# A change to a kernel

A Trainium2 kernel in Tile. Each change is traced through the code before it is run; then its result is given, and at the end why.

## The inputs

From the reference program:

~~~python
D_MODEL = 1024
BATCH = 1
SEQ = 512
DEPTH = 2
N_MIXERS = 2
EPS = 1e-6
A_EXPAND = 2
A_WIDTH = A_EXPAND * D_MODEL
A_CHUNK = 128
A_HEADS = 16
A_HEAD_DIM = A_WIDTH // A_HEADS
B_GROUPS = ((128, 1), (512, 4), (2048, 16))
B_N_GROUPS = len(B_GROUPS)
B_HEADS = 16
B_HEAD_DIM = 64
B_WIDTH = B_HEADS * B_HEAD_DIM
B_QKV = B_N_GROUPS * 3 * B_WIDTH
B_TOTAL_HEADS = B_N_GROUPS * B_HEADS
REL_BUCKETS = 32
REL_EXACT = 8
REL_MAX_DISTANCE = 1024
N_A_LAYERS = (DEPTH + 1) // 2
N_B_LAYERS = DEPTH // 2
NEG_INF = -1e30
N_MEM = 256
N_A_LAYERS_2 = DEPTH // 2
N_B_LAYERS_2 = DEPTH - N_A_LAYERS_2
QBLOCK = 128
TOK_HEADS = 12
HEAD_DIM = 64
MEM_HEADS = 4
MEM_HEAD_DIM = 64
TOK_WIDTH = TOK_HEADS * HEAD_DIM
MEM_WIDTH = MEM_HEADS * MEM_HEAD_DIM
MIX_WIDTH = TOK_WIDTH + MEM_WIDTH
MLA_Q_RANK = 256
MLA_KV_RANK = 128
MLA_NOPE = 64
MLA_ROPE = 32
MLA_V = HEAD_DIM
ROPE_THETA = 10000.0
MLA_IN = MLA_Q_RANK + MLA_KV_RANK + MLA_ROPE + MEM_WIDTH
NSA_GROUPS = 2
NSA_BRANCHES = 3
def setup_inputs(seed=0):
    out = dict(first_inputs(seed))
    for name, value in second_inputs(seed + 1).items():
        if name != "x":
            out[name + "_2"] = value
    return out
def setup_inputs(seed=0):
    import zlib
    import numpy as np
    out = dict(_drawn_inputs(seed))
    spreads = {}
    factors = {'mla_q_norm_g_2': 8.0,
     'mla_kv_norm_g_2': 8.0,
     'cmp_pos_2': 5.051,
     'cmp_b1_2': 28.338,
     'mem_2': 2.824,
     'w_mem_kv_2': 2.788}
    for name, (base, spread) in spreads.items():
        noise = np.random.default_rng([zlib.crc32(name.encode()), seed]).standard_normal(out[name].shape)
        drawn = base * np.exp(spread * noise) if base else spread * noise
        out[name] = __import__('jax').numpy.asarray(drawn.astype(out[name].dtype))
    for name, factor in factors.items():
        out[name] = (out[name] * factor).astype(out[name].dtype)
    return out
~~~

## The kernel

This version passes the check below. Parts that the changes do not touch are left out, as marked.

~~~python
import math
from contextlib import ExitStack
import numpy as np
import concourse.bass as bass
import concourse.tile as tile
from concourse import mybir
from concourse._compat import with_exitstack
from concourse.masks import make_identity
F32 = mybir.dt.float32
F32R = mybir.dt.float32r
I32 = mybir.dt.int32
AF = mybir.ActivationFunctionType
ALU = mybir.AluOpType
AX = mybir.AxisListType
NEG = -1e30
ALPHA = 4.0 ** 0.25
VL = 896
FF = 2816
NFC = FF // 128
@with_exitstack
def tile_model(ctx: ExitStack, tc: tile.TileContext, a: dict, out: bass.AP, upto: int = 99):
    nc = tc.nc
    cp = ctx.enter_context(tc.tile_pool(name="cp", bufs=1))
    wp = ctx.enter_context(tc.tile_pool(name="wp", bufs=4))
    sp = ctx.enter_context(tc.tile_pool(name="sp", bufs=1))
    pp = ctx.enter_context(tc.tile_pool(name="pp", bufs=2, space=bass.MemoryType.PSUM))
    dp = ctx.enter_context(tc.tile_pool(name="dp", bufs=1, space=bass.MemoryType.DRAM))
    seq = [0]
    pend = []
    def flush():
        while pend:
            pend.pop(0)()
    def nm(s):
        seq[0] += 1
        return f"{s}_{seq[0]}"
    def slab(shape, dt=F32, n="s4"):
        return sp.tile(list(shape), dt, tag="s4", bufs=26, name=nm(n))
    def pslab(shape, dt=F32, n="p4"):
        return sp.tile(list(shape), dt, tag="p4", bufs=11, name=nm(n))
    def t2(shape=(128, 512), dt=F32, n="t2"):
        return sp.tile(list(shape), dt, tag="t2", bufs=8, name=nm(n))
    def sm(shape=(128, 16), dt=F32, n="sm"):
        return sp.tile(list(shape), dt, tag="sm", bufs=16, name=nm(n))
    def ps(tag):
        return pp.tile([128, 512], F32, tag=tag, name=nm(tag))
    def f(t):
        return t.bitcast(F32)
    mm = nc.tensor.matmul
    act = nc.scalar.activation
    tt = nc.vector.tensor_tensor
    ts = nc.vector.tensor_scalar
    stt = nc.vector.scalar_tensor_tensor
    ident = cp.tile([128, 128], F32, name="ident")
    make_identity(nc, ident)
    flip = [0]
    def evac(dst, src, scale=None):
        flip[0] ^= 1
        if flip[0]:
            act(dst, src, AF.Copy, scale=1.0 if scale is None else scale)
        elif scale is None:
            nc.vector.tensor_copy(dst, src)
        else:
            ts(dst, src, scale, None, ALU.mult)
    def split(dst_hi, dst_lo, src):
        act(dst_hi, src, AF.Copy)
        tt(dst_lo, src, f(dst_hi), ALU.subtract)
    def wblk(src, n=1024, late=False):
        raw = wp.tile([128, 1024], F32, tag="wr", bufs=2, name=nm("wr"))[:, :n]
        if late:
            hi, lo = (pslab([128, 1024], F32R, "wt")[:, :n] for _ in range(2))
        else:
            hi, lo = (wp.tile([128, 1024], F32R, tag=g, name=nm(g))[:, :n] for g in ("wh", "wl"))
        nc.sync.dma_start(raw, src)
        act(hi, raw, AF.Copy)
        tt(lo, raw, f(hi), ALU.subtract)
        return hi, lo
    def rsqrt(v, n):
        t = sm((128, n), n="rt")
        r = sm((128, n), n="rr")
        y = sm((128, n), n="ry")
        ts(t.bitcast(I32), v.bitcast(I32), 1, None, ALU.logical_shift_right)
        ts(r.bitcast(I32), t.bitcast(I32), -1, 0x5F3759DF, ALU.mult, ALU.add)
        ts(y, v, -0.5, None, ALU.mult)
        for _ in range(3):
            if n == 1:
                stt(t, r, r, y, ALU.mult, ALU.mult)
            else:
                tt(t, r, r, ALU.mult)
                tt(t, t, y, ALU.mult)
            stt(r, t, 1.5, r, ALU.add, ALU.mult)
        return r
    def bcast(src, n=1024, pool=None):
        t = (pool or slab)([128, 1024], n="bc")[:, :n]
        nc.gpsimd.dma_start(t, src.partition_broadcast(128))
        return t
    class XT:
        def __init__(self, nk, ncol=512):
            per = 1024 // ncol
            self.per, self.ncol, self.nk = per, ncol, nk
            self.h = [slab([128, per, ncol], F32R, "xh") for _ in range(nk // per)]
            self.l = [slab([128, per, ncol], F32R, "xl") for _ in range(nk // per)]
        def __call__(self, k):
            j, r = divmod(k, self.per)
            return self.h[j][:, r, :], self.l[j][:, r, :]
        def fill(self, t, src):
            per = self.per
            for j in range(self.nk // 4):
                p = ps("pc" if j % 2 == 0 else "pd")
                for c in range(4):
                    nc.tensor.transpose(p[:, 128 * c : 128 * c + 128], src[:, 128 * (4 * j + c) : 128 * (4 * j + c) + 128], ident)
                pv = p.rearrange("p (c q) -> p c q", c=4)
                for c in range(0, 4, per):
                    i = (4 * j + c) // per
                    split(self.h[i][:, :, 128 * t : 128 * t + 128], self.l[i][:, :, 128 * t : 128 * t + 128], pv[:, c : c + per])
    class YT:
        def __init__(self, nk, np4=0, claim=False):
            self.np4 = np4
            self.s = {}
            if claim:
                for k in range(nk):
                    self.slot(k)
                    nc.gpsimd.tensor_copy(self.s[k][0:1, 0, 0:2], ident[0:1, 0:2])
        def slot(self, k):
            if k not in self.s:
                self.s[k] = (pslab if k < self.np4 else slab)([128, 2, 512], F32R, "yt")
            s = self.s[k]
            return s[:, 0, :], s[:, 1, :]
        def __call__(self, k):
            return self.slot(k)
    def passes(A, B):
        return ((A[0], B[0]), (A[0], B[1]), (A[1], B[0]))
    def tproj(p, w, xT, nk=8, c0=0, c1=512, wcol=128, m=128):
        n, last = 0, 3 * nk - 1
        for k in range(nk):
            wk = tuple(v[:, k * wcol : k * wcol + m] for v in w)
            xk = tuple(v[:, c0:c1] for v in xT(k))
            for l, r in passes(wk, xk):
                mm(p[:m, c0:c1], l, r, start=n == 0, stop=n == last)
                n += 1
    def nproj(yT, nk, wsrc, consume, tail=4):
        nb = nk // 2
        tail = min(tail, nb)
        for half in range(2):
            tags = ("pc", "pc", "pd", "pd") if half == 0 else ("pa", "pa", "pb", "pb")
            acc = [ps(tags[t]) for t in range(4)]
            def step(w, b, t):
                for kk in range(2):
                    k = 2 * b + kk
                    yk = tuple(v[:, 128 * t : 128 * t + 128] for v in yT(k))
                    wk = tuple(v[:, 512 * kk : 512 * kk + 512] for v in w)
                    for i, (l, r) in enumerate(passes(yk, wk)):
                        mm(acc[t], l, r, start=k == 0 and i == 0, stop=k == nk - 1 and i == 2)
            nt = tail if half == 1 else 0
            for b in range(nb - nt):
                w = wblk(wsrc[half, b])
                for t in range(4):
                    step(w, b, t)
            if nt:
                ws = [wblk(wsrc[half, b], late=True) for b in range(nb - nt, nb)]
            for t in range(4):
                if nt:
                    for i, b in enumerate(range(nb - nt, nb)):
                        step(ws[i], b, t)
                flush()
                consume(half, t, acc[t])
    X = [None] * 4
    def new_x():
        for t in range(4):
            X[t] = slab([128, 1024], n="x")
    new_x()
    def dump():
        for t in range(4):
            nc.sync.dma_start(out[0, 128 * t : 128 * t + 128, :], X[t])
    def sumsq(src, n):
        s = sm((128, 1), n="ss")
        j = t2((128, n), n="junk")
        act(j, src, AF.Square, accum_out=s)
        return s
    def pre_norm(t, g, hT):
        s = sm((128, 2), n="ss2")
        for h in range(2):
            j = t2(n="junk")
            act(j, X[t][:, 512 * h : 512 * h + 512], AF.Square, accum_out=s[:, h : h + 1])
        v = sm((128, 1), n="v")
        tt(v, s[:, 0:1], s[:, 1:2], ALU.add)
        ts(v, v, 1.0 / 1024, 1e-6, ALU.mult, ALU.add)
        r = rsqrt(v, 1)
        h_ = pslab([128, 1024], n="h")
        stt(h_, X[t], r, g, ALU.mult, ALU.mult)
        pend.append(lambda: hT.fill(t, h_))
    rb = cp.tile([32, 48], F32, name="rb")
    nc.gpsimd.dma_start(rb, a["rel_bias"])
    vrep = dp.tile([16, 128, VL], F32, name="vrep")
    def make_bias():
# ... lines 195 to 200 left out
            p = ps("pd")
            mm(p[:16, :n], rb[:, 16 * g : 16 * g + 16], oh[:, o : o + n], start=True, stop=True)
            tt(vec[:, o : o + n], p[:16, :n], msk[:, o : o + n], ALU.add)
        vd = dp.tile([16, VL], F32, name="vd")
# ... lines 205 to 209 left out
    def mem_load():
        ms = [pslab([128, 1024], n="mem") for _ in range(2)]
        for t in range(2):
            nc.sync.dma_start(ms[t], a["mem"][128 * t : 128 * t + 128, :])
        return ms
    def mem_T(ms):
        mT = XT(8, 256)
        for t in range(2):
            mT.fill(t, ms[t])
        return mT
    def mem_kv(L, mT):
        kd = dp.tile([128, 2, 256], F32, name=f"memk{L}")
        vd = dp.tile([128, 2, 256], F32, name=f"memv{L}")
# ... lines 223 to 225 left out
            p = ps("pa")
# ... lines 227 to 232 left out
            p = ps("pb")
# ... lines 234 to 243 left out
    def post_rms(acc, ss, t, g, nxt):
        v = sm((128, 1), n="v")
        tt(v, ss[:, 0:1], ss[:, 1:2], ALU.add)
        ts(v, v, 1.0 / 1024, 1e-6, ALU.mult, ALU.add)
        r = rsqrt(v, 1)
        for h in range(2):
            u = t2(n="u")
            stt(u, acc[h], r, g[:, 512 * h : 512 * h + 512], ALU.mult, ALU.mult)
            nc.gpsimd.tensor_tensor(X[t][:, 512 * h : 512 * h + 512], X[t][:, 512 * h : 512 * h + 512], u, ALU.add)
        if nxt:
            nxt(t)
    def rms_consumer(g, nxt):
        st = {}
        def consume(half, t, p):
            if half == 0:
                st[t] = (sm((128, 2), n="pss"), [None, None])
            j = t2(n="junk")
            act(j, p, AF.Square, accum_out=st[t][0][:, half : half + 1])
            st[t][1][half] = p
            if half == 1:
                post_rms(st[t][1], st[t][0], t, g, nxt)
        return consume
    def gmlp(hT, nxt):
# ... lines 267 to 271 left out
        stats = sp.tile([128, 4, 8, 6], F32, tag="st", bufs=1, name="gst")
# ... lines 273 to 275 left out
                p = ps("pa" if t % 2 else "pb")
# ... lines 277 to 295 left out
        def vnorm(j):
            for t in range(4):
                o = vg[j][:, t, :]
                c = 256 * (j % 4)
                stt(o, o, mvs[t][:, 0:1], gb[2 * (j // 4)][:, c : c + 256], ALU.subtract, ALU.mult)
                stt(o, o, rs[t], gb[2 * (j // 4) + 1][:, c : c + 256], ALU.mult, ALU.add)
        yT = YT(16, 7)
        for d in range(16):
            pu, pg = ps("pa"), ps("pb")
# ... lines 305 to 317 left out
            pq = ps("pc")
# ... lines 319 to 328 left out
    def dilated(hT, nxt):
# ... lines 330 to 336 left out
        yT = YT(8)
        for q4 in range(4):
            V = [pslab([128, 4, 256], n="V") for _ in range(3)]
# ... lines 340 to 342 left out
                    p = ps("pa" if b % 2 else "pb")
# ... lines 344 to 356 left out
            for hp in (2 * q4, 2 * q4 + 1):
# ... lines 358 to 360 left out
                    p = ps("pa")
# ... lines 362 to 371 left out
                po = ps("pb")
                for e in range(2):
                    hd = 2 * hp + e
                    R = slice(64 * e, 64 * e + 64)
# ... lines 376 to 383 left out
                    P = [Ph[t // 2][:, t % 2] for t in range(4)]
# ... lines 385 to 392 left out
                        sc = ps("pc")
# ... lines 394 to 411 left out
                    PT = []
                    for blk in range(4):
                        p = ps("pd")
# ... lines 415 to 432 left out
    def ln_consumer(L, i, scale, nxt):
        g = bcast(a["ln_g"][L, i])
        b = bcast(a["ln_b"][L, i])
        st = {}
        def consume(half, t, p):
            if half == 0:
                st[t] = sm((128, 12), n="lst")
            xs = X[t][:, 512 * half : 512 * half + 512]
            if scale is None:
                tt(xs, p, xs, ALU.add)
            else:
                stt(xs, p, scale, xs, ALU.mult, ALU.add)
            nc.vector.bn_stats(st[t][:, 6 * half : 6 * half + 6], xs)
            if half == 1:
                mv = sm((128, 2), n="mv")
                nc.vector.bn_aggr(mv, st[t].rearrange("p (a b) -> p a b", a=2))
                v = sm((128, 1), n="v")
                ts(v, mv[:, 1:2], 1e-5, None, ALU.add)
                r = rsqrt(v, 1)
                stt(X[t][:, :512], X[t][:, :512], mv[:, 0:1], g[:, :512], ALU.subtract, ALU.mult)
                stt(X[t][:, :512], X[t][:, :512], r, b[:, :512], ALU.mult, ALU.add)
                stt(X[t][:, 512:], X[t][:, 512:], mv[:, 0:1], g[:, 512:], ALU.subtract, ALU.mult)
                stt(X[t][:, 512:], X[t][:, 512:], r, b[:, 512:], ALU.mult, ALU.add)
                nxt(t)
        return consume
    def scale_x():
        for t in range(4):
            nc.gpsimd.tensor_scalar(X[t], X[t], ALPHA, None, ALU.mult)
    def next_T():
        box = []
        def nxt(t):
            if not box:
                box.append(XT(8))
            pend.append(lambda: box[0].fill(t, X[t]))
        return box, nxt
    def ffn(L, i, xT, nxt):
        yT = YT(NFC, 11)
        w0 = 2
        def fin(j, pg, pu):
            s = t2(n="sl")
            act(s, pg, AF.Silu)
            tt(s, s, pu, ALU.mult)
            split(*yT.slot(j), s)
        wsrc = a["ffn_gu"][L, i]
        pr = [(ps("pa"), ps("pb")) for _ in range(w0)]
# ... lines 478 to 486 left out
        for j in range(w0, NFC):
            pg, pu = ps("pa"), ps("pb")
            tproj(pg, wblk(wsrc[2 * j]), xT)
            tproj(pu, wblk(wsrc[2 * j + 1]), xT)
            fin(j, pg, pu)
        nproj(yT, NFC, a["ffn_down"][L, i], ln_consumer(L, 0 if i == 0 else 2, 0.5, nxt))
    class Causal:
        def __init__(self, b=None):
            self.a = pslab([128, 896], n="Pa")
            self.b = t2((128, 384), n="Pb") if b is None else b
        def __getitem__(self, t):
            return (self.b[:, 0:128], self.b[:, 128:384], self.a[:, 0:384], self.a[:, 384:896])[t]
    def causal_pt(P):
        PT = []
        for js in ((0,), (1,), (2, 3)):
            p = ps("pd")
            o = 0
            cols = {}
            for j in js:
                cols[j] = (o, 512 - 128 * j)
                for t in range(j, 4):
                    nc.tensor.transpose(p[:, o : o + 128], P[t][:, 128 * j : 128 * j + 128], ident)
                    o += 128
            s = t2(n="pt")
            evac(s[:, :o], p[:, :o])
            for j in js:
                PT.append(s[:, cols[j][0] : cols[j][0] + cols[j][1]])
        return PT
    def mem_attn(L, qm, yT, k0):
        kd, vd = memkv[L]
        mk = t2((128, 2, 256), n="mk")
        mv = t2((128, 2, 256), n="mv")
        nc.gpsimd.dma_start(mk, kd)
        nc.gpsimd.dma_start(mv, vd)
        for c in range(2):
            po = ps("pb")
            for e in range(2):
                R = slice(64 * e, 64 * e + 64)
                P = pslab([128, 4, 256], n="Pm")
                nmx = sm((128, 4), n="nmx")
                den = sm((128, 4), n="den")
                for tp in range(2):
                    sc = ps("pc")
                    for i in range(2):
                        t = 2 * tp + i
                        mm(sc[:, 256 * i : 256 * i + 256], qm[R, c, 128 * t : 128 * t + 128], mk[R, c, :], start=True, stop=True)
                    nc.vector.tensor_reduce(nmx[:, 2 * tp : 2 * tp + 2], sc.rearrange("p (t k) -> p t k", t=2), AX.X, ALU.max, negate=True)
                    for i in range(2):
                        t = 2 * tp + i
                        act(P[:, t], sc[:, 256 * i : 256 * i + 256], AF.Exp, bias=nmx[:, t : t + 1], accum_out=den[:, t : t + 1])
                nc.vector.reciprocal(den, den)
                for t in range(4):
                    ts(P[:, t], P[:, t], den[:, t : t + 1], None, ALU.mult)
                for j in range(2):
                    p = ps("pd")
                    for t in range(4):
                        nc.tensor.transpose(p[:, 128 * t : 128 * t + 128], P[:, t, 128 * j : 128 * j + 128], ident)
                    s = t2(n="pt")
                    evac(s, p)
                    mm(po[R, :], mv[:, j, 128 * c + 64 * e : 128 * c + 64 * e + 64], s, start=j == 0, stop=j == 1)
            split(*yT.slot(k0 + c), po)
    def causal_scores(P, fill, bias, scale):
        mx = sm((128, 4), n="mx")
        den = sm((128, 4), n="den")
        for t in range(4):
            nk = 128 * t + 128
            sc = ps("pc" if t % 2 else "pa")
            fill(sc, t, nk)
            nc.vector.tensor_tensor_reduce(P[t], sc[:, :nk], bias[:, 512 - nk :], 1.0, -3e38, ALU.add, ALU.max, mx[:, t : t + 1])
        ts(mx, mx, -scale, None, ALU.mult)
        for t in range(4):
            act(P[t], P[t], AF.Exp, bias=mx[:, t : t + 1], scale=scale, accum_out=den[:, t : t + 1])
        ts(den, den, 1e-30, None, ALU.max)
        nc.vector.reciprocal(den, den)
        return den
    def mla(xT, nxt):
        SC = 96.0 ** -0.5
        mrq = slab([128, 2, 512], n="mrq")
        mask, rq = mrq[:, 0], mrq[:, 1]
        nc.gpsimd.dma_start(mask, a["c_causal"])
        nc.gpsimd.dma_start(rq, a["c_ropeq"])
        rk = sp.tile([128, 4, 2, 32], F32, tag="st", bufs=1, name="rk")
        nc.gpsimd.dma_start(rk, a["c_ropek"])
        gq = sm((128, 3), n="gq")
        nc.gpsimd.dma_start(gq, a["mla_g"])
        acc = [ps("pa" if t < 2 else "pb") for t in range(4)]
        ws = [wblk(a["mla_in"][b], 896) for b in range(4)]
        for t in range(4):
            if t == 3:
                flush()
            n = 0
            for b in range(4):
                for kk in range(2):
                    xk = tuple(v[:, 128 * t : 128 * t + 128] for v in xT(2 * b + kk))
                    wk = tuple(v[:, 448 * kk : 448 * kk + 448] for v in ws[b])
                    for l, r in passes(xk, wk):
                        mm(acc[t][:, :448], l, r, start=n == 0, stop=n == 23)
                        n += 1
        scale_x()
        qm = slab([128, 2, 512], n="qm")
        cT = YT(3)
        kr = slab([128, 512], n="kr")
        for t in range(4):
            s = sm((128, 2), n="css")
            j = t2(n="junk")
            act(j[:, :256], acc[t][:, :256], AF.Square, accum_out=s[:, 0:1])
            act(j[:, 256:384], acc[t][:, 256:384], AF.Square, accum_out=s[:, 1:2])
            v = sm((128, 2), n="cv")
            ts(v[:, 0:1], s[:, 0:1], 1.0 / 256, 1e-6, ALU.mult, ALU.add)
            ts(v[:, 1:2], s[:, 1:2], 1.0 / 128, 1e-6, ALU.mult, ALU.add)
            r = rsqrt(v, 2)
            cn = t2(n="cn")
            ts(cn[:, :256], acc[t][:, :256], r[:, 0:1], None, ALU.mult)
            ts(cn[:, 256:384], acc[t][:, 256:384], r[:, 1:2], None, ALU.mult)
            tmp = sp.tile([128, 2, 32], F32, tag="pcmp", bufs=2, name=nm("ktmp"))
            tt(tmp, acc[t][:, 384:448].rearrange("p (a b) -> p a b", a=2), rk[:, t], ALU.mult)
            k4 = cn[:, 384:512].rearrange("p (c d) -> p c d", c=4)
            tt(k4, tmp[:, 0:1, :].to_broadcast([128, 4, 32]), tmp[:, 1:2, :].to_broadcast([128, 4, 32]), ALU.add)
            p = ps("pd")
            for c in range(4):
                nc.tensor.transpose(p[:, 128 * c : 128 * c + 128], cn[:, 128 * c : 128 * c + 128], ident)
            cs = slice(128 * t, 128 * t + 128)
            for c in range(3):
                pc = p[:, 128 * c : 128 * c + 128]
                h_, l_ = cT.slot(c)
                act(h_[:, cs], pc, AF.Copy, scale=gq[:, c : c + 1])
                stt(l_[:, cs], pc, gq[:, c : c + 1], f(h_[:, cs]), ALU.mult, ALU.subtract)
            nc.vector.tensor_copy(kr[:, cs], p[:, 384:512])
        for c in range(2):
            p = ps("pa")
            tproj(p, wblk(a["mla_qm"][c]), xT)
            evac(qm[:, c, :], p, 0.125)
        vh = [pslab([128, 4, 256], n="vh") for _ in range(3)]
        wv_ = wblk(a["mla_uv"], 768)
        for t in range(4):
            for h in range(3):
                p = ps("pb")
                ck = tuple(v[:, 128 * t : 128 * t + 128] for v in cT(2))
                for i, (l, r) in enumerate(passes(ck, tuple(v[:, 256 * h : 256 * h + 256] for v in wv_))):
                    mm(p[:, :256], l, r, start=i == 0, stop=i == 2)
                evac(vh[h][:, t, :], p[:, :256])
        qh, kh = {}, {}
        def heads(grp):
            wk_ = wblk(a["mla_uk"][grp], 256)
            wq_ = wblk(a["mla_uq"][grp])
            for c in (2 * grp, 2 * grp + 1):
                kh[c] = slab([128, 2, 512], n="kh")
                qh[c] = slab([128, 2, 512], n="qh")
                p = ps("pa")
                for i, (l, r) in enumerate(passes(tuple(v[:, 128 * (c % 2) : 128 * (c % 2) + 128] for v in wk_), cT(2))):
                    mm(p, l, r, start=i == 0, stop=i == 2)
                for e in range(2):
                    R = slice(64 * e, 64 * e + 64)
                    Q = slice(64 - 64 * e, 128 - 64 * e)
                    evac(kh[c][R, e], p[R])
                    nc.gpsimd.tensor_copy(kh[c][Q, e], kr[Q])
                for e in range(2):
                    p = ps("pa")
                    n = 0
                    for k in range(2):
                        o = 512 * (c % 2) + 256 * e + 128 * k
                        for l, r in passes(tuple(v[:, o : o + 128] for v in wq_), cT(k)):
                            mm(p, l, r, start=n == 0, stop=n == 5)
                            n += 1
                    R = slice(64 * e, 64 * e + 64)
                    Q = slice(64 - 64 * e, 128 - 64 * e)
                    act(qh[c][R, e], p[R], AF.Copy)
                    tt(qh[c][Q, e], p[Q], rq[Q], ALU.mult)
        yT = YT(8, 0, True)
        def attend(c):
            po = ps("pb")
            for e in range(2):
                h = 2 * c + e
                R = slice(64 * e, 64 * e + 64)
                P = Causal()
                def fill(sc, t, nk):
                    mm(sc[:, :nk], qh[c][:, e, 128 * t : 128 * t + 128], kh[c][:, e, :nk], start=True, stop=True)
                den = causal_scores(P, fill, mask, SC)
                for t in range(4):
                    ts(P[t], P[t], den[:, t : t + 1], None, ALU.mult)
                PT = causal_pt(P)
                for j in range(4):
                    mm(po[R, 128 * j :], vh[h // 4][:, j, 64 * (h % 4) : 64 * (h % 4) + 64], PT[j], start=j == 0, stop=j == 3)
            split(*yT.slot(c), po)
        heads(0)
        mem_attn(0, qm, yT, 6)
        heads(1)
        attend(0)
        attend(1)
        heads(2)
        for c in range(2, 6):
            attend(c)
        order = [6, 7, 0, 1, 2, 3, 4, 5]
        nproj(lambda k: yT(order[k]), 8, a["w_out"][0], ln_consumer(0, 1, None, nxt))
    shared = {}
    def nsa_kv(xT):
        kd = dp.tile([2, 128, 512], F32, name="nsa_k")
        vd = dp.tile([128, 2, 4, 128], F32, name="nsa_v")
        kcd = dp.tile([128, 64], F32, name="nsa_kc")
        vcd = dp.tile([32, 2, 64], F32, name="nsa_vc")
        pos = sp.tile([128, 2, 16], F32, tag="st", bufs=1, name="cpos")
        nc.gpsimd.dma_start(pos, a["cmp_pos"])
        zz_ = []
        w0 = [wblk(a["nsa_k"][c]) for c in range(4)]
        pk = [ps("pa"), ps("pa"), ps("pb"), ps("pb")]
        for half in range(2):
            for c in range(4):
                tproj(pk[c], w0[c], xT, c0=256 * half, c1=256 * half + 256)
            flush()
        for j in range(2):
            p = pk[j]
            zz = [pslab([128, 1024], n="z"), slab([128, 1024], n="zl")]
            z = zz[0].rearrange("p (g t) -> p g t", g=2)
            for g in range(2):
                s = p[64 * g : 64 * g + 64]
                evac(z[0:64, g, :], s)
                evac(z[64:128, g, 0:511], s[:, 1:512])
            zl = zz[1][:, :992].rearrange("p (a g n) -> p a g n", a=16, g=2)
            for g in range(2):
                zs = z[:, g, :]
                for hh in range(2):
                    src = bass.AP(zs.tensor, zs.offset + 16 * hh, [list(zs.ap[0]), [2, 8], [16, 31]])
                    pz = pos[:, j, 8 * hh : 8 * hh + 8].unsqueeze(2).to_broadcast([128, 8, 31])
                    tt(zl[:, 8 * hh : 8 * hh + 8, g, :], src, pz, ALU.add)
            zh, zo = (pslab([128, 16, 62], F32R, n="zr") for _ in range(2))
            zf = zl.rearrange("p a g n -> p a (g n)")
            act(zh, zf, AF.Copy)
            tt(zo, zf, f(zh), ALU.subtract)
            zz_.append((zh, zo))
        for i in range(2):
            s = t2(n="nk")
            evac(s, pk[2 + i])
            nc.gpsimd.dma_start(kd[i], s)
# ... lines 720 to 722 left out
            p = ps("pb")
# ... lines 724 to 732 left out
        for j in range(2):
            zh, zo = zz_[j]
            pcm = ps("pb")
# ... lines 736 to 748 left out
            pt = ps("pc")
# ... lines 750 to 755 left out
            po = ps("pd")
            if j == 0:
                for c in range(2):
                    mm(po[:, :62], w2[:, c].rearrange("p a d -> p (a d)"), ht[:, c, :], start=c == 0, stop=c == 1)
                s = t2((128, 62), n="kc")
                nc.vector.tensor_copy(s, po[:, :62])
                nc.gpsimd.dma_start(kcd[:, :62], s)
            else:
                for g in range(2):
                    for c in range(2):
                        mm(po[:31, 64 * g : 64 * g + 64], ht[:, c, 31 * g : 31 * g + 31], w2[:, c, 0], start=c == 0, stop=c == 1)
                s = t2((31, 2, 64), n="vc")
                nc.vector.tensor_copy(s, po[:31, :128].rearrange("p (g d) -> p g d", g=2))
                nc.gpsimd.dma_start(vcd[0:31], s)
        shared.update(kd=kd, vd=vd, kcd=kcd, vcd=vcd)
    def nsa(xT, nxt):
        kh = [slab([128, 2, 512], F32R, n="kh") for _ in range(2)]
        kl = [slab([128, 2, 512], F32R, n="kl") for _ in range(2)]
        for i in range(2):
            kf = pslab([128, 2, 512], n="kf")
            for g in range(2):
                for e in range(2):
                    nc.gpsimd.dma_start(kf[64 * e : 64 * e + 64, g, :], shared["kd"][i, 64 * g : 64 * g + 64, :])
            act(kh[i], kf, AF.Copy)
            tt(kl[i], kf, f(kh[i]), ALU.subtract)
        vv = slab([128, 2, 4, 128], n="nv")
        nc.gpsimd.dma_start(vv, shared["vd"])
        kvc = slab([128, 64 + 128], n="kvc")
        kc, vc = kvc[:, :62], kvc[:31, 64:].rearrange("p (g d) -> p g d", g=2)
        nc.gpsimd.dma_start(kc, shared["kcd"][:, :62])
        nc.gpsimd.dma_start(vc, shared["vcd"][0:31])
        rm = sm((128, 1), n="rm")
        nc.gpsimd.dma_start(rm, a["c_row"])
        G = sp.tile([128, 4, 36], F32, tag="st", bufs=1, name="gates")
        qa = [slab([128, 2, 512], n="nq") for _ in range(4)]
        order = (6, 7, 0, 1, 2, 3, 4, 5)
        w0 = [wblk(a["nsa_q"][c]) for c in order[:4]]
        pq = [ps("pa"), ps("pa"), ps("pb"), ps("pb")]
        for half in range(2):
            for i in range(4):
                tproj(pq[i], w0[i], xT, c0=256 * half, c1=256 * half + 256)
            flush()
        scale_x()
        for i, c in enumerate(order):
            if i >= 4:
                p = ps("pa")
                tproj(p, wblk(a["nsa_q"][c]), xT)
            else:
                p = pq[i]
            evac(qa[c // 2][:, c % 2, :], p, 0.125)
        p = ps("pb")
        tproj(p, wblk(a["nsa_gate"], 288), xT, wcol=36, m=36)
        gt = t2((36, 512), n="gt")
        act(gt, p[:36], AF.Tanh, scale=0.5)
        ts(gt, gt, 0.5, 0.5, ALU.mult, ALU.add)
        p = ps("pb")
        for t in range(4):
            nc.tensor.transpose(p[:, 36 * t : 36 * t + 36], gt[:, 128 * t : 128 * t + 128], ident[:36, :36])
        nc.vector.tensor_copy(G, p[:, :144].rearrange("p (t c) -> p t c", t=4))
        G4 = G.rearrange("p t (h b) -> p t h b", b=3)
        ts(G4[:, 0, :, 0], G4[:, 0, :, 0], rm, None, ALU.mult)
        yT = YT(8, 0, True)
        pcs = [slab([128, 2, 3, 4, 32], n="Pc") for _ in range(2)]
        for g in range(2):
            for e in range(2):
                cb = t2((128, 3, 4, 31), n="cb")
                nc.gpsimd.dma_start(cb, a["c_alibic"][:, 6 * g + e : 6 * g + e + 5 : 2])
                R = slice(64 * e, 64 * e + 64)
                sc = ps("pa")
                for j in range(3):
                    c = 3 * g + j
                    for t in range(4):
                        o = 128 * j + 32 * t
                        mm(sc[:, o : o + 31], qa[c // 2][R, c % 2, 128 * t : 128 * t + 128], kc[R, 31 * g : 31 * g + 31], start=True, stop=True)
                P3 = pcs[g][:, e].rearrange("p h t n -> p (h t) n")[:, :, :31]
                mx = sm((128, 12), n="mx")
                dc = sm((128, 12), n="dc")
                tt(P3, sc[:, :384].rearrange("p (h n) -> p h n", n=32)[:, :, :31], cb.rearrange("p h t n -> p (h t) n"), ALU.add)
                nc.vector.tensor_reduce(mx, P3, AX.X, ALU.max)
                tt(P3, P3, mx.unsqueeze(2).to_broadcast([128, 12, 31]), ALU.subtract)
                act(P3, P3, AF.Exp)
                nc.vector.tensor_reduce(dc, P3, AX.X, ALU.add)
                ts(dc, dc, 1e-30, None, ALU.max)
                nc.vector.reciprocal(dc, dc)
                d3 = dc.rearrange("p (h t) -> p h t", t=4)
                tt(d3, d3, G4[:, :, 6 * g + e : 6 * g + e + 5 : 2, 0].rearrange("p t h -> p h t"), ALU.mult)
                tt(P3, P3, dc.unsqueeze(2).to_broadcast([128, 12, 31]), ALU.mult)
        mem_attn(1, qa[3], yT, 6)
        for c in range(6):
            qs = slab([128, 2, 512], F32R, n="qs")
            ab = slab([128, 2, 512], n="ab")
            nc.gpsimd.dma_start(ab, a["c_alibi"][:, 2 * c : 2 * c + 2, :])
            for e in range(2):
                R = slice(64 * e, 64 * e + 64)
                Q = slice(64 - 64 * e, 128 - 64 * e)
                act(qs[R, e], qa[c // 2][R, c % 2], AF.Copy)
                tt(qs[Q, e], qa[c // 2][R, c % 2], f(qs[R, e]), ALU.subtract)
            po = ps("pb")
            for e in range(2):
                h = 2 * c + e
                g = h // 6
                R = slice(64 * e, 64 * e + 64)
                Ps = []
                Pb = pslab([128, 768], n="Pb")
                for br in range(2):
                    P = Causal(Pb[:, 384 * br : 384 * br + 384])
                    Ps.append(P)
                    def fill(sc, t, nk):
                        qt = qs[:, e, 128 * t : 128 * t + 128]
                        mm(sc[:, :nk], qt, kh[br][:, g, :nk], start=True, stop=False)
                        mm(sc[:, :nk], qt, kl[br][:, g, :nk], start=False, stop=True)
                    den = causal_scores(P, fill, ab[:, e], 1.0)
                    tt(den, den, G4[:, :, h, br + 1], ALU.mult)
                    for t in range(4):
                        ts(P[t], P[t], den[:, t : t + 1], None, ALU.mult)
                p = ps("pd")
                for t in range(4):
                    nc.tensor.transpose(p[:31, 128 * t : 128 * t + 128], pcs[g][:, e, c % 3, t, :31], ident)
                pct = t2(n="pct")
                evac(pct[:31], p[:31])
                mm(po[R, :], vc[:, g, :], pct[:31], start=True, stop=False)
                for br in range(2):
                    PT = causal_pt(Ps[br])
                    for j in range(4):
                        mm(po[R, 128 * j :], vv[:, br, j, 64 * g : 64 * g + 64], PT[j], start=False, stop=br == 1 and j == 3)
            split(*yT.slot(c), po)
        ok = [6, 7, 0, 1, 2, 3, 4, 5]
        nproj(lambda k: yT(ok[k]), 8, a["w_out"][1], ln_consumer(1, 1, None, nxt))
    def stop(n):
        if upto == n:
            dump()
            return True
        return False
    ms = mem_load()
    for t in range(4):
# ... lines 891 to 899 left out
    def nxt_b(t):
        if upto == 1:
            return
        if not box:
            box.append(XT(8))
            box.append(bcast(a["norm_pre"][1]))
        pre_norm(t, box[1], box[0])
    gmlp(hT, nxt_b)
# ... lines 908 to 911 left out
    xb, nx = next_T()
    dilated(box[0], nx if upto > 2 else (lambda t: None))
    if stop(2):
        return
    def emit(t):
        nc.sync.dma_start(out[0, 128 * t : 128 * t + 128, :], X[t])
# ... lines 918 to 941 left out
def _tpack(w):
    k, n = w.shape
    return w.reshape(k // 128, 128, n // 128, 128).transpose(2, 1, 0, 3).reshape(n // 128, 128, k)
def _npack(w):
    k, n = w.shape
    return w.reshape(k // 256, 2, 128, n // 512, 512).transpose(3, 0, 2, 1, 4).reshape(n // 512, k // 256, 128, 1024)
def _vpack(w):
    k, n = w.shape
    return w.reshape(2, 4, 128, n // 256, 256).transpose(3, 0, 2, 1, 4).reshape(n // 256, 2, 128, 1024)
def _bucket(rel):
    n = np.abs(rel)
    nf = np.maximum(n, 1).astype(np.float32)
    large = 8 + (np.log(nf / np.float32(8)) / np.float32(math.log(128.0)) * np.float32(8)).astype(np.int32)
    large = np.minimum(large, 15)
    return np.where(rel > 0, 16, 0) + np.where(n < 8, n, large)
# ... lines 957 to 960 left out
    mk = np.zeros((16, VL), f32)
# ... lines 962 to 994 left out
def _layout(i):
    A = {k: np.asarray(v) for k, v in i.items()}
# ... lines 997 to 1051 left out
def kernel(**inputs):
# ... lines 1053 to 1057 left out
    for name, v in _layout(inputs).items():
        arrays[f"in_{name}_dram"] = v
        aps[name] = nc.dram_tensor(f"in_{name}_dram", v.shape, mybir.dt.from_np(v.dtype), kind="ExternalInput").ap()
    out = nc.dram_tensor("out_0_dram", (1, 512, 1024), F32, kind="ExternalOutput").ap()
# ... lines 1062 to 1066 left out
~~~

## The check

Each version is built for the chip and then run in the instruction-level simulator with its race detector on. The run must end, and the outputs must be finite and agree with the reference within bounds. A version can fail by a data race, a semaphore race, a deadlock, NaN or inf, wrong values, a read of memory that it has not written, or a refusal by the build. The simulator fills memory that was never written with NaN and refuses most reads of bytes that still belong to an earlier tile. Tile gives a tile its slot at its first write; tiles of one tag take their slots in the order in which the code first writes them, while other ready work may be reordered; a deadlock over slots is found when the kernel is built. The race detector takes semaphore waits and drains, with what follows from them, as order. Queue order serves between TensorE's matmuls and transposes, except in the row-tile case below; on another engine it does not order a compute instruction's write after an earlier compute instruction's read, whatever the distance. It also counts as data races, when nothing orders them, two engines on one PSUM bank and 32-partition quadrant, reads included; two matmuls from different row tiles of one tiling mode into one bank and quadrant; and two Pool instructions in which different Q7 cores both read or both write the same 16 partitions, the cores being counted from each operand's start partition. A wait on an engine's compute instruction covers its earlier compute instructions. Most reads of SBUF or PSUM bytes last written under another tensor's name are refused, padding included.

## Change 1, to the kernel above

~~~diff
--- before.py
+++ after.py
@@ -117,9 +117,11 @@
             self.np4 = np4
             self.s = {}
             if claim:
-                for k in range(nk):
-                    self.slot(k)
-                    nc.gpsimd.tensor_copy(self.s[k][0:1, 0, 0:2], ident[0:1, 0:2])
+                self.claim(range(nk))
+        def claim(self, ks):
+            for k in ks:
+                self.slot(k)
+                nc.gpsimd.tensor_copy(self.s[k][0:1, 0, 0:2], ident[0:1, 0:2])
         def slot(self, k):
             if k not in self.s:
                 self.s[k] = (pslab if k < self.np4 else slab)([128, 2, 512], F32R, "yt")
@@ -518,33 +520,61 @@
         mv = t2((128, 2, 256), n="mv")
         nc.gpsimd.dma_start(mk, kd)
         nc.gpsimd.dma_start(mv, vd)
-        for c in range(2):
-            po = ps("pb")
-            for e in range(2):
-                R = slice(64 * e, 64 * e + 64)
-                P = pslab([128, 4, 256], n="Pm")
-                nmx = sm((128, 4), n="nmx")
-                den = sm((128, 4), n="den")
-                for tp in range(2):
-                    sc = ps("pc")
-                    for i in range(2):
-                        t = 2 * tp + i
-                        mm(sc[:, 256 * i : 256 * i + 256], qm[R, c, 128 * t : 128 * t + 128], mk[R, c, :], start=True, stop=True)
-                    nc.vector.tensor_reduce(nmx[:, 2 * tp : 2 * tp + 2], sc.rearrange("p (t k) -> p t k", t=2), AX.X, ALU.max, negate=True)
-                    for i in range(2):
-                        t = 2 * tp + i
-                        act(P[:, t], sc[:, 256 * i : 256 * i + 256], AF.Exp, bias=nmx[:, t : t + 1], accum_out=den[:, t : t + 1])
-                nc.vector.reciprocal(den, den)
+        po = {}
+        def head(c, e):
+            R = slice(64 * e, 64 * e + 64)
+            P = pslab([128, 4, 256], n="Pm")
+            nmx = sm((128, 4), n="nmx")
+            den = sm((128, 4), n="den")
+            for tp in range(2):
+                sc = ps("pc")
+                for i in range(2):
+                    t = 2 * tp + i
+                    mm(sc[:, 256 * i : 256 * i + 256], qm[R, c, 128 * t : 128 * t + 128], mk[R, c, :], start=True, stop=True)
+                nc.vector.tensor_reduce(nmx[:, 2 * tp : 2 * tp + 2], sc.rearrange("p (t k) -> p t k", t=2), AX.X, ALU.max, negate=True)
+                for i in range(2):
+                    t = 2 * tp + i
+                    act(P[:, t], sc[:, 256 * i : 256 * i + 256], AF.Exp, bias=nmx[:, t : t + 1], accum_out=den[:, t : t + 1])
+            yield
+            nc.vector.reciprocal(den, den)
+            for t in range(4):
+                ts(P[:, t], P[:, t], den[:, t : t + 1], None, ALU.mult)
+            yield
+            if e == 0:
+                po[c] = ps("pb")
+            PT = []
+            for j in range(2):
+                p = ps("pd")
                 for t in range(4):
-                    ts(P[:, t], P[:, t], den[:, t : t + 1], None, ALU.mult)
-                for j in range(2):
-                    p = ps("pd")
-                    for t in range(4):
-                        nc.tensor.transpose(p[:, 128 * t : 128 * t + 128], P[:, t, 128 * j : 128 * j + 128], ident)
-                    s = t2(n="pt")
-                    evac(s, p)
-                    mm(po[R, :], mv[:, j, 128 * c + 64 * e : 128 * c + 64 * e + 64], s, start=j == 0, stop=j == 1)
-            split(*yT.slot(k0 + c), po)
+                    nc.tensor.transpose(p[:, 128 * t : 128 * t + 128], P[:, t, 128 * j : 128 * j + 128], ident)
+                s = t2(n="pt")
+                evac(s, p)
+                PT.append(s)
+            for j in range(2):
+                mm(po[c][R, :], mv[:, j, 128 * c + 64 * e : 128 * c + 64 * e + 64], PT[j], start=j == 0, stop=j == 1)
+            if e == 1:
+                split(*yT.slot(k0 + c), po[c])
+            yield
+        return pipeline([head(c, e) for c in range(2) for e in range(2)])
+    def pipeline(heads):
+        prev = None
+        for h in heads:
+            next(h)
+            yield
+            if prev is not None:
+                next(prev)
+                yield
+            next(h)
+            prev = h
+        yield
+        next(prev)
+    def run(gen, fillers=()):
+        fillers = list(fillers)
+        for _ in gen:
+            if fillers:
+                fillers.pop(0)()
+        for x in fillers:
+            x()
     def causal_scores(P, fill, bias, scale):
         mx = sm((128, 4), n="mx")
         den = sm((128, 4), n="den")
@@ -556,9 +586,14 @@
         ts(mx, mx, -scale, None, ALU.mult)
         for t in range(4):
             act(P[t], P[t], AF.Exp, bias=mx[:, t : t + 1], scale=scale, accum_out=den[:, t : t + 1])
+        return den
+    def causal_norm(P, den, gate=None):
         ts(den, den, 1e-30, None, ALU.max)
         nc.vector.reciprocal(den, den)
-        return den
+        if gate is not None:
+            tt(den, den, gate, ALU.mult)
+        for t in range(4):
+            ts(P[t], P[t], den[:, t : t + 1], None, ALU.mult)
     def mla(xT, nxt):
         SC = 96.0 ** -0.5
         mrq = slab([128, 2, 512], n="mrq")
@@ -625,57 +660,59 @@
                 for i, (l, r) in enumerate(passes(ck, tuple(v[:, 256 * h : 256 * h + 256] for v in wv_))):
                     mm(p[:, :256], l, r, start=i == 0, stop=i == 2)
                 evac(vh[h][:, t, :], p[:, :256])
-        qh, kh = {}, {}
-        def heads(grp):
-            wk_ = wblk(a["mla_uk"][grp], 256)
-            wq_ = wblk(a["mla_uq"][grp])
-            for c in (2 * grp, 2 * grp + 1):
-                kh[c] = slab([128, 2, 512], n="kh")
-                qh[c] = slab([128, 2, 512], n="qh")
-                p = ps("pa")
-                for i, (l, r) in enumerate(passes(tuple(v[:, 128 * (c % 2) : 128 * (c % 2) + 128] for v in wk_), cT(2))):
-                    mm(p, l, r, start=i == 0, stop=i == 2)
+        qh, kh, wg = {}, {}, {}
+        def keys(c):
+            if c % 2 == 0:
+                wg[c // 2] = (wblk(a["mla_uk"][c // 2], 256), wblk(a["mla_uq"][c // 2]))
+            kh[c] = slab([128, 2, 512], n="kh")
+            qh[c] = slab([128, 2, 512], n="qh")
+            p = ps("pa")
+            for i, (l, r) in enumerate(passes(tuple(v[:, 128 * (c % 2) : 128 * (c % 2) + 128] for v in wg[c // 2][0]), cT(2))):
+                mm(p, l, r, start=i == 0, stop=i == 2)
+            for e in range(2):
+                R = slice(64 * e, 64 * e + 64)
+                Q = slice(64 - 64 * e, 128 - 64 * e)
+                evac(kh[c][R, e], p[R])
+                nc.gpsimd.tensor_copy(kh[c][Q, e], kr[Q])
+        def queries(c, e):
+            p = ps("pa")
+            n = 0
+            for k in range(2):
+                o = 512 * (c % 2) + 256 * e + 128 * k
+                for l, r in passes(tuple(v[:, o : o + 128] for v in wg[c // 2][1]), cT(k)):
+                    mm(p, l, r, start=n == 0, stop=n == 5)
+                    n += 1
+            R = slice(64 * e, 64 * e + 64)
+            Q = slice(64 - 64 * e, 128 - 64 * e)
+            act(qh[c][R, e], p[R], AF.Copy)
+            tt(qh[c][Q, e], p[Q], rq[Q], ALU.mult)
+        def parts(*cs):
+            for c in cs:
+                yield lambda c=c: keys(c)
                 for e in range(2):
-                    R = slice(64 * e, 64 * e + 64)
-                    Q = slice(64 - 64 * e, 128 - 64 * e)
-                    evac(kh[c][R, e], p[R])
-                    nc.gpsimd.tensor_copy(kh[c][Q, e], kr[Q])
-                for e in range(2):
-                    p = ps("pa")
-                    n = 0
-                    for k in range(2):
-                        o = 512 * (c % 2) + 256 * e + 128 * k
-                        for l, r in passes(tuple(v[:, o : o + 128] for v in wq_), cT(k)):
-                            mm(p, l, r, start=n == 0, stop=n == 5)
-                            n += 1
-                    R = slice(64 * e, 64 * e + 64)
-                    Q = slice(64 - 64 * e, 128 - 64 * e)
-                    act(qh[c][R, e], p[R], AF.Copy)
-                    tt(qh[c][Q, e], p[Q], rq[Q], ALU.mult)
+                    yield lambda c=c, e=e: queries(c, e)
         yT = YT(8, 0, True)
-        def attend(c):
-            po = ps("pb")
-            for e in range(2):
-                h = 2 * c + e
-                R = slice(64 * e, 64 * e + 64)
-                P = Causal()
-                def fill(sc, t, nk):
-                    mm(sc[:, :nk], qh[c][:, e, 128 * t : 128 * t + 128], kh[c][:, e, :nk], start=True, stop=True)
-                den = causal_scores(P, fill, mask, SC)
-                for t in range(4):
-                    ts(P[t], P[t], den[:, t : t + 1], None, ALU.mult)
-                PT = causal_pt(P)
-                for j in range(4):
-                    mm(po[R, 128 * j :], vh[h // 4][:, j, 64 * (h % 4) : 64 * (h % 4) + 64], PT[j], start=j == 0, stop=j == 3)
-            split(*yT.slot(c), po)
-        heads(0)
-        mem_attn(0, qm, yT, 6)
-        heads(1)
-        attend(0)
-        attend(1)
-        heads(2)
-        for c in range(2, 6):
-            attend(c)
+        po = {}
+        def head(c, e):
+            R = slice(64 * e, 64 * e + 64)
+            P = Causal()
+            def fill(sc, t, nk):
+                mm(sc[:, :nk], qh[c][:, e, 128 * t : 128 * t + 128], kh[c][:, e, :nk], start=True, stop=True)
+            den = causal_scores(P, fill, mask, SC)
+            yield
+            causal_norm(P, den)
+            yield
+            if e == 0:
+                po[c] = ps("pb")
+            h = 2 * c + e
+            PT = causal_pt(P)
+            for j in range(4):
+                mm(po[c][R, 128 * j :], vh[h // 4][:, j, 64 * (h % 4) : 64 * (h % 4) + 64], PT[j], start=j == 0, stop=j == 3)
+            if e == 1:
+                split(*yT.slot(c), po[c])
+            yield
+        run(mem_attn(0, qm, yT, 6), parts(0, 1))
+        run(pipeline([head(c, e) for c in range(6) for e in range(2)]), parts(2, 3, 4, 5))
         order = [6, 7, 0, 1, 2, 3, 4, 5]
         nproj(lambda k: yT(order[k]), 8, a["w_out"][0], ln_consumer(0, 1, None, nxt))
     shared = {}
@@ -796,10 +833,15 @@
                 tproj(pq[i], w0[i], xT, c0=256 * half, c1=256 * half + 256)
             flush()
         scale_x()
+        yT = YT(8)
+        yT.claim((6, 7))
+        mem = mem_attn(1, qa[3], yT, 6)
         for i, c in enumerate(order):
             if i >= 4:
                 p = ps("pa")
                 tproj(p, wblk(a["nsa_q"][c]), xT)
+                for _ in range(2):
+                    next(mem)
             else:
                 p = pq[i]
             evac(qa[c // 2][:, c % 2, :], p, 0.125)
@@ -814,7 +856,8 @@
         nc.vector.tensor_copy(G, p[:, :144].rearrange("p (t c) -> p t c", t=4))
         G4 = G.rearrange("p t (h b) -> p t h b", b=3)
         ts(G4[:, 0, :, 0], G4[:, 0, :, 0], rm, None, ALU.mult)
-        yT = YT(8, 0, True)
+        run(mem)
+        yT.claim(range(6))
         pcs = [slab([128, 2, 3, 4, 32], n="Pc") for _ in range(2)]
         for g in range(2):
             for e in range(2):
@@ -840,45 +883,48 @@
                 d3 = dc.rearrange("p (h t) -> p h t", t=4)
                 tt(d3, d3, G4[:, :, 6 * g + e : 6 * g + e + 5 : 2, 0].rearrange("p t h -> p h t"), ALU.mult)
                 tt(P3, P3, dc.unsqueeze(2).to_broadcast([128, 12, 31]), ALU.mult)
-        mem_attn(1, qa[3], yT, 6)
-        for c in range(6):
-            qs = slab([128, 2, 512], F32R, n="qs")
-            ab = slab([128, 2, 512], n="ab")
-            nc.gpsimd.dma_start(ab, a["c_alibi"][:, 2 * c : 2 * c + 2, :])
-            for e in range(2):
-                R = slice(64 * e, 64 * e + 64)
-                Q = slice(64 - 64 * e, 128 - 64 * e)
-                act(qs[R, e], qa[c // 2][R, c % 2], AF.Copy)
-                tt(qs[Q, e], qa[c // 2][R, c % 2], f(qs[R, e]), ALU.subtract)
-            po = ps("pb")
-            for e in range(2):
-                h = 2 * c + e
-                g = h // 6
-                R = slice(64 * e, 64 * e + 64)
-                Ps = []
-                Pb = pslab([128, 768], n="Pb")
-                for br in range(2):
-                    P = Causal(Pb[:, 384 * br : 384 * br + 384])
-                    Ps.append(P)
-                    def fill(sc, t, nk):
-                        qt = qs[:, e, 128 * t : 128 * t + 128]
-                        mm(sc[:, :nk], qt, kh[br][:, g, :nk], start=True, stop=False)
-                        mm(sc[:, :nk], qt, kl[br][:, g, :nk], start=False, stop=True)
-                    den = causal_scores(P, fill, ab[:, e], 1.0)
-                    tt(den, den, G4[:, :, h, br + 1], ALU.mult)
-                    for t in range(4):
-                        ts(P[t], P[t], den[:, t : t + 1], None, ALU.mult)
-                p = ps("pd")
-                for t in range(4):
-                    nc.tensor.transpose(p[:31, 128 * t : 128 * t + 128], pcs[g][:, e, c % 3, t, :31], ident)
-                pct = t2(n="pct")
-                evac(pct[:31], p[:31])
-                mm(po[R, :], vc[:, g, :], pct[:31], start=True, stop=False)
-                for br in range(2):
-                    PT = causal_pt(Ps[br])
-                    for j in range(4):
-                        mm(po[R, 128 * j :], vv[:, br, j, 64 * g : 64 * g + 64], PT[j], start=False, stop=br == 1 and j == 3)
-            split(*yT.slot(c), po)
+        po, qs, ab = {}, {}, {}
+        def head(c, e):
+            if e == 0:
+                qs[c] = slab([128, 2, 512], F32R, n="qs")
+                ab[c] = slab([128, 2, 512], n="ab")
+                nc.gpsimd.dma_start(ab[c], a["c_alibi"][:, 2 * c : 2 * c + 2, :])
+            h = 2 * c + e
+            g = h // 6
+            R = slice(64 * e, 64 * e + 64)
+            Q = slice(64 - 64 * e, 128 - 64 * e)
+            act(qs[c][R, e], qa[c // 2][R, c % 2], AF.Copy)
+            tt(qs[c][Q, e], qa[c // 2][R, c % 2], f(qs[c][R, e]), ALU.subtract)
+            Ps, dens = [], []
+            Pb = pslab([128, 768], n="Pb")
+            for br in range(2):
+                P = Causal(Pb[:, 384 * br : 384 * br + 384])
+                Ps.append(P)
+                def fill(sc, t, nk):
+                    qt = qs[c][:, e, 128 * t : 128 * t + 128]
+                    mm(sc[:, :nk], qt, kh[br][:, g, :nk], start=True, stop=False)
+                    mm(sc[:, :nk], qt, kl[br][:, g, :nk], start=False, stop=True)
+                dens.append(causal_scores(P, fill, ab[c][:, e], 1.0))
+            yield
+            for br in range(2):
+                causal_norm(Ps[br], dens[br], G4[:, :, h, br + 1])
+            yield
+            if e == 0:
+                po[c] = ps("pb")
+            p = ps("pd")
+            for t in range(4):
+                nc.tensor.transpose(p[:31, 128 * t : 128 * t + 128], pcs[g][:, e, c % 3, t, :31], ident)
+            pct = t2(n="pct")
+            evac(pct[:31], p[:31])
+            mm(po[c][R, :], vc[:, g, :], pct[:31], start=True, stop=False)
+            for br in range(2):
+                PT = causal_pt(Ps[br])
+                for j in range(4):
+                    mm(po[c][R, 128 * j :], vv[:, br, j, 64 * g : 64 * g + 64], PT[j], start=False, stop=br == 1 and j == 3)
+            if e == 1:
+                split(*yT.slot(c), po[c])
+            yield
+        run(pipeline([head(c, e) for c in range(6) for e in range(2)]))
         ok = [6, 7, 0, 1, 2, 3, 4, 5]
         nproj(lambda k: yT(ok[k]), 8, a["w_out"][1], ln_consumer(1, 1, None, nxt))
     def stop(n):
~~~

### Trace

1. The hunks, in order.
 - `YT`: claiming moves into a method `claim(ks)`; it touches tags s4/p4 and makes a Pool write to `[0:1, 0, 0:2]`.
 - `mem_attn`: the body becomes a generator `head(c, e)` with three stages. Tags: p4 (`Pm`), sm (`nmx`, `den`), t2 (`mk`, `mv`, `pt`), PSUM pc, pd, pb.
 - New `pipeline` and `run`.
 - `causal_scores` loses the clamp and reciprocal; `causal_norm` takes them, the gate and the scaling.
 - `mla`: `heads(grp)` becomes `keys`, `queries` and `parts`, used as fillers between stages. Tags s4, wr, wh/wl, pa.
 - `nsa`: slots 6 and 7 of `yT` are claimed before the query loop, memory attention is advanced inside that loop, and the heads are pipelined.

2. Name question: does the parameter `claim` hide the method? `self.claim(range(nk))` is an attribute lookup and no instance attribute has that name, so the method is found. `pipeline` is defined after `mem_attn` but before any call of it.

3. `pipeline`, run for four heads. h0: stage 1, yield 1, stage 2. h1: stage 1, yield 2, h0 stage 3, yield 3, h1 stage 2. h2 gives yields 4 and 5, h3 gives 6 and 7, then yield 8 and h3 stage 3. Each head receives exactly three `next` calls and has three `yield`s, so no StopIteration arises. In `nsa`, i = 4..7 makes 8 `next(mem)` calls and lands on yield 8; `run(mem)` performs the last stage 3.

4. Does `mem` in `nsa` read `qa[3]` too early? `order` begins 6, 7, so `evac(qa[3][:, 0])` and `evac(qa[3][:, 1])` are coded at i = 0 and 1, and the first `next(mem)` comes at i = 4. `mk` and `mv` are filled by DMA inside the `mem_attn` call, which has no yield of its own. The source `memkv[1]` is made in partly omitted `mem_kv`, and the old call read the same tiles. Every read has an earlier coded writer.

5. PSUM slots, two per tag. In the `nsa` loop p(pa) is open across two `next(mem)` calls; those use pc, pd and pb only. `pq[2]` and `pq[3]` (pb) are evacuated at i = 2, 3, before `po[0]`. After yield 8, `po[1]` is open (allocated in h2's stage 3, coded before yield 7). The gate tile takes the second pb, is read by `act(gt, p[:36], ...)` and is released; the transpose tile then takes that slot and is read into `G`. `po[1]` needs neither. So pb peaks at two without a cycle.

6. PSUM in `mla`. Scores use pa and pc, and each tile is read by `tensor_tensor_reduce` within the stage. `keys` and `queries` finish with pa inside one filler. Stage 3 uses pd (evacuated within `causal_pt`) and one `po[c]` on pb. `po[c]` opens at e = 0 and is split at e = 1, before `po[c+1]` opens. No tile of pa or pc survives a yield.

7. Does interleaving spoil an accumulation group? `po[c][0:64]` runs its start..stop in one stage, `po[c][64:128]` in another. These cover different quadrants, and the Trainium skill's PSUM page gives the zero region as the bank times the quadrants written, so the e = 1 start leaves the e = 0 sums alone. Nothing else writes that bank while it is open. `mem_attn` score matmuls use row tile 0 or 64 by e, but each `sc` tile sees only one of them. A reused pc bank waits for the reduce and Exp reads of the old tile, hence for its matmuls.

8. Same-bank readers: `split(..., po[c])` has the scalar copy first, and `tt` reads `f(dst_hi)`, so the vector read follows it. `nmx` likewise orders the reduce before Exp on `sc`.

9. Are `mla` heads fed before use? Fillers, one per yield: keys(2), q(2,0), q(2,1), keys(3), q(3,0), q(3,1), keys(4), q(4,0), q(4,1), keys(5), q(5,0), q(5,1). Head index 4 (c = 2) scores after yield 7, when seven fillers have run, covering c = 2 and 3. Index 6 (c = 3) scores after yield 11. Index 8 (c = 4) scores after yield 15, with all twelve done. For c = 0, 1 the six fillers of the memory run fit its eight yields. The lambdas bind `c=c, e=e`.

10. s4 in `mla`, 26 slots. X 4, `mrq` 1, `qm` 1, `cT` 3, `kr` 1, `yT` 8 make 18; c = 0, 1 add 4 for 22. At keys(2), with `qm` done, 17 + 6 = 23. At keys(3) both c = 0 scores have been coded, leaving c = 1, 2, 3: again 23. At keys(4) c = 1 is done: 23. wh and wl hold four: two groups of two blocks, and `wg[0]` is finished before keys(2) writes.

11. s4 in `nsa`, by first writes. X 4, `xT` 8, kh/kl 4, `vv` 1, `kvc` 1 are 18. Claims 6 and 7 come before the `qa` writes: 20, then four `qa`: 24. `xT` ends at the gate, leaving 16; six claims give 22, `pcs` 24, and `qa[3]` dies with memory attention: 23. `qs`, `ab` make 25. For c = 1, `ab[1]` takes the last slot and `qs[1]` waits for c = 0's pair, whose last reads are the scores of head (0,1), coded earlier. A wait on earlier work is no cycle.

12. Other tags. t2 (8): in `mla` two `Pb` plus three `pt`; in the `nsa` gate region `mk`, `mv`, `gt` and two `pt`. p4 (11): `nsa` has 3 per head, two heads live, 6; `mla` has `vh` 3 plus 2. sm (16): `rm` with memory tiles at most about five live; in the `nsa` heads, the new head's four. `st` (1): `G` is written after `pos` has ended and stays until the heads finish. None of these counts passes its tag's slots.

13. Arithmetic: are `den` clamp, reciprocal, gate and scaling intact? `causal_norm(Ps[br], dens[br], G4[:, :, h, br + 1])` applies clamp, reciprocal, [128,4] gate and scale in the old order, and `mla` passes no gate. `fill` closes over `br`, but is called within that same trip. Stage 1 at each e prepares `qs[c][R, e]` and `qs[c][Q, e]`, both halves of the plane that `fill` reads.

14. Operand legality: the `qs` subtract keeps both SBUF inputs at R's start. Pool claims read and write partition 0 on core 0; the `kr` copies read each half always through the same cores. `evac` may now alternate differently, but both forms write F32 tiles from PSUM. In `mem_attn`, `PT` is two full tiles and both matmuls follow their evacuations.

15. Weighing. No fault is found. The riskiest new access is the memory scores' read of `qa[3]` amid the query loop; `order = (6, 7, ...)` with evacuation at i = 0, 1 closes it. The next risk, slots in tag s4 with early claims, tops out at 25 of 26 by the count in step 11, though omitted callers could hold a further slab. The forecast is that it will pass.

Verdict before the run: it passes the check (chance of passing: 86 in 100).

### Result

The version passed the check.

## Why change 1 passed

A near version deadlocked:

~~~text
DeadlockException: Deadlock detected!
Tile nq_2881_19154 (needed by I-19417, InstActivation from kernel.py::59) is waiting for a slot of tag 's4' of pool 'sp' (bufs=26); all of that tag's slots are held by kh_2869_19125, kh_2870_19126, kl_2871_19127, kl_2872_19128, kvc_2876_19145, nv_2875_19143, x_1_74, x_2_75, x_3_76, x_4_77, xh_2840_18925, xh_2841_18926, xh_2842_18927, xh_2843_18928, xl_2844_18929, xl_2845_18930, xl_2846_18931, xl_2847_18932, yt_2900_19397, yt_2901_19399, yt_2902_19401, yt_2903_19403, yt_2904_19405, yt_2905_19407, yt_2906_19409, yt_2907_19411.
[cut]
~~~

From that version to this one:

~~~diff
--- before.py
+++ after.py
@@ -118,7 +118,9 @@
             self.s = {}
             if claim:
-                for k in range(nk):
-                    self.slot(k)
-                    nc.gpsimd.tensor_copy(self.s[k][0:1, 0, 0:2], ident[0:1, 0:2])
+                self.claim(range(nk))
+        def claim(self, ks):
+            for k in ks:
+                self.slot(k)
+                nc.gpsimd.tensor_copy(self.s[k][0:1, 0, 0:2], ident[0:1, 0:2])
         def slot(self, k):
             if k not in self.s:
@@ -832,5 +834,6 @@
             flush()
         scale_x()
-        yT = YT(8, 0, True)
+        yT = YT(8)
+        yT.claim((6, 7))
         mem = mem_attn(1, qa[3], yT, 6)
         for i, c in enumerate(order):
@@ -855,4 +858,5 @@
         ts(G4[:, 0, :, 0], G4[:, 0, :, 0], rm, None, ALU.mult)
         run(mem)
+        yT.claim(range(6))
         pcs = [slab([128, 2, 3, 4, 32], n="Pc") for _ in range(2)]
         for g in range(2):
~~~

The deciding place is tag `s4` in `nsa` when the first `qa` tile is written. Eighteen slots are then held besides the `yt` tiles: X 4, `xh`/`xl` 8, `kh`/`kl` 4, `nv` 1, `kvc` 1. Four `qa` tiles must still fit while `xT` stays live for the `nsa_q` projections at `i >= 4` and the gate.

The near version wrote all eight `yt` tiles first, through `yT = YT(8, 0, True)`. Its message lists exactly that: 18 + 8 = 26 holders, with `nq_2881_19154` waiting. The `yt` tiles last until `nproj`. The `xT` tiles wait for later projections into `ps("pa")`, whose slots `pq[0]` and `pq[1]` hold until they are evacuated into the very `nq` tile that has no slot. That is the cycle as the printed code gives it; the part of the message shown names only the waiting tile and the holders.

Here `yT.claim((6, 7))` writes only the two tiles that memory attention needs, so 18 + 2 + 4 = 24 fit. `yT.claim(range(6))` stands after the gate and `run(mem)`, when the eight `xT` slots and `qa[3]` have had their last readers in the code. The rule, that a slot is taken at the first write and first writes of one tag follow code order, comes from the stated check; the message shows it biting.

On a chip. No chip run of this version is shown, and a pass in the simulator leaves that open.

The trace in hindsight. The forecast was right. Step 11 decided it: it counts 20 after the claims of 6 and 7 and 24 after four `qa`, and places the other six claims after `xT` has ended. Step 15 is false in "tops out at 25 of 26 by the count in step 11". Step 11 itself gives `ab[1]` "the last slot", so the count reaches 26; `qs[1]` then waits for `qs[0]` or `ab[0]`, whose last reads are coded earlier, in the scores of head (0,1). The pass settles that wait and the doubt over omitted callers holding a further slab. Step 4 relied on partly omitted `mem_kv` for the source of `mk` and `mv`.

To carry over. When first writes of long-lived tiles move ahead of a loop that still allocates from the same tag, count that tag's holders at each first write, and check that every slot awaited is freed by work that does not itself need the waiting tile.
